# A change to a kernel

A Trainium2 kernel in Tile. Each change is traced through the code before it is run; then its result is given, and at the end why.

## The inputs

From the reference program:

~~~python
D_MODEL = 1024
BATCH = 1
SEQ = 1024
DEPTH = 2
CHUNK = 64
N_EVEN = (DEPTH + 1) // 2
N_ODD = DEPTH // 2
EPS = 1e-6
LRU_WIDTH = D_MODEL // 2
LRU_HEADS = 8
LRU_HEAD_DIM = LRU_WIDTH // LRU_HEADS
LRU_CONV = 4
LRU_C = 8.0
SCONV_WIDTH = D_MODEL // 2
SCONV_K = 3
EVEN_IN = 2 * LRU_WIDTH + 3 * SCONV_WIDTH
SPLIT_EVEN = (LRU_WIDTH, 2 * LRU_WIDTH, 2 * LRU_WIDTH + SCONV_WIDTH, 2 * LRU_WIDTH + 2 * SCONV_WIDTH)
EVEN_MIX = LRU_WIDTH + SCONV_WIDTH
POOL_WIDTH = D_MODEL // 2
POOL_WINDOWS = (2, 4, 8, 16)
POOL_GROUPS = len(POOL_WINDOWS)
POOL_GROUP = POOL_WIDTH // POOL_GROUPS
HGRN_WIDTH = D_MODEL // 2
HGRN_HEADS = 4
HGRN_DK = HGRN_WIDTH // HGRN_HEADS
HGRN_DV = HGRN_WIDTH // HGRN_HEADS
ODD_IN = POOL_WIDTH + 4 * HGRN_WIDTH
SPLIT_ODD = (POOL_WIDTH, POOL_WIDTH + HGRN_WIDTH, POOL_WIDTH + 2 * HGRN_WIDTH, POOL_WIDTH + 3 * HGRN_WIDTH)
ODD_MIX = POOL_WIDTH + HGRN_WIDTH
FFN_DIM = 256 * ((8 * D_MODEL // 3 + 255) // 256)
FFN_K = 3
~~~

The reference program's inputs, by name, type and shape:

~~~text
x: float32 [1, 1024, 1024]
g_mix: float32 [2, 1024]
g_ffn: float32 [2, 1024]
g_final: float32 [1024]
w_in_even: float32 [1, 1024, 2560]
w_out_even: float32 [1, 1024, 1024]
lru_conv_w: float32 [1, 4, 512]
lru_conv_b: float32 [1, 512]
lru_wa: float32 [1, 8, 64, 64]
lru_ba: float32 [1, 512]
lru_wi: float32 [1, 8, 64, 64]
lru_bi: float32 [1, 512]
lru_lambda: float32 [1, 512]
sconv_w: float32 [1, 3, 512]
w_in_odd: float32 [1, 1024, 2560]
w_out_odd: float32 [1, 1024, 1024]
pool_w: float32 [1, 4, 128, 128]
pool_scale: float32 [1, 512]
hgrn_lb_logits: float32 [1, 512]
hgrn_norm_g: float32 [1, 512]
ffn_w_up: float32 [2, 1024, 2816]
ffn_w_gate: float32 [2, 1024, 2816]
ffn_conv_w: float32 [2, 3, 2816]
ffn_conv_b: float32 [2, 2816]
ffn_w_down: float32 [2, 2816, 1024]
~~~

## The kernel

This version passes the check below.

~~~python
from contextlib import ExitStack, nullcontext
import numpy as np
import concourse.bass as bass
import concourse.tile as tile
from concourse import mybir
from concourse.masks import make_identity
from concourse._compat import with_exitstack
F32 = mybir.dt.float32
F32R = mybir.dt.float32r
U8 = mybir.dt.uint8
AF = mybir.ActivationFunctionType
ALU = mybir.AluOpType
P = 128
S = 1024
D = 1024
KT = D // P
FFN = 2816
NF = FFN // P
EPS = 1e-6
WIN = (2, 4, 8, 16)
LEVELS = (1, 2, 4, 8, 16, 32, 64)
CHUNKS = ((11, 11), (9, 9))
KODD = (3, 4, 5, 6, 2, 1, 0, 7)
NEVEN = tuple(t for i in range(4) for t in (i, 4 + i)) + tuple(t for i in range(4) for t in (8 + i, 16 + i, 12 + i))
ORDER = "H0 f2 g0 q1 O0 H1 q3 g1 q2 H2 f3 g2 O1 g3 H3 u2 O2 u3 P2 P3 u1 O3 P1 u0"
YAT = (3, 4, 7, 8)
_PCOLS = [
    ("g_mix", 16), ("g_ffn", 16), ("g_final", 8),
    ("lru_conv_w", 16), ("lru_conv_b", 4), ("lru_ba", 4), ("lru_bi", 4), ("lru_lambda", 4),
    ("sconv_w", 12), ("pool_scale", 4), ("hgrn_lb_logits", 4), ("hgrn_norm_g", 4),
    ("ffn_conv_w", 2 * 3 * NF), ("ffn_conv_b", 2 * NF),
]
PCOL = {}
_o = 0
for _n, _w in _PCOLS:
    PCOL[_n] = _o
    _o += _w
NPC = _o
@with_exitstack
def trunk_kernel(ctx, tc, xT, wie, wout, wio, wv, wug, wdn, wgate, wpool, params, masks, pinv, yT):
    nc = tc.nc
    cpool = ctx.enter_context(tc.tile_pool(name="cpool", bufs=1))
    rawp = ctx.enter_context(tc.tile_pool(name="rawp", bufs=3))
    whp = ctx.enter_context(tc.tile_pool(name="whp", bufs=5))
    qp = ctx.enter_context(tc.tile_pool(name="qp", bufs=41))
    pm = ctx.enter_context(tc.tile_pool(name="pm", bufs=3, space=bass.MemoryType.PSUM))
    pa = ctx.enter_context(tc.tile_pool(name="pa", bufs=2, space=bass.MemoryType.PSUM))
    dp = ctx.enter_context(tc.tile_pool(name="dp", bufs=1, space=bass.MemoryType.DRAM))
    V, A, G, T = nc.vector, nc.scalar, nc.gpsimd, nc.tensor
    prm = cpool.tile([P, NPC], F32, name="prm")
    nc.sync.dma_start(prm, params)
    def pc(name, i):
        c = PCOL[name] + i
        return prm[:, c:c + 1]
    def pcs(name, n):
        c = PCOL[name]
        return prm[:, c:c + n]
    ident = cpool.tile([P, P], F32, name="ident")
    make_identity(nc, ident)
    ones = cpool.tile([P, P], F32, name="ones")
    V.memset(ones, 1.0)
    ones_r = cpool.tile([P, P], F32R, name="ones_r")
    V.tensor_copy(ones_r, ones)
    warm = cpool.tile([P, 8], F32, name="warm")
    A.activation(warm, ones[:, :8], AF.Copy)
    wps = pa.tile([P, 4, P], F32, tag="aux", name="wps")
    for j in range(16):
        T.matmul(wps[:, j % 4, :], ones, ones, start=True, stop=True)
    V.tensor_copy(warm, wps[:, 0, :8])
    mhalf = cpool.tile([P, 8], F32, name="mhalf")
    V.memset(mhalf, -0.5)
    msk = cpool.tile([P, 15, P], U8, name="msk")
    xsp = dp.tile([D, S], F32, name="xsp")
    cnt = [0]
    def uid(s):
        cnt[0] += 1
        return f"{s}_{cnt[0]}"
    def wtile(s):
        return qp.tile([P, S], F32, tag="q", name=uid(s))
    class Halves:
        def __init__(self, s):
            self.t = [qp.tile([P, S], F32R, tag="q", name=uid(s)) for _ in range(2)]
        def __getitem__(self, key):
            p, a, c = key
            return self.t[a][p, c]
    def hltile(s):
        return Halves(s)
    def optile(s):
        return qp.tile([P, 2, 512], F32R, tag="q", name=uid(s))
    def split(dst, src, gcol=None):
        if gcol is None:
            A.activation(dst[:, 0, :], src, AF.Copy)
            V.tensor_tensor(dst[:, 1, :], src, dst[:, 0, :].bitcast(F32), ALU.subtract)
        else:
            A.activation(dst[:, 0, :], src, AF.Identity, scale=gcol)
            V.scalar_tensor_tensor(dst[:, 1, :], src, gcol, dst[:, 0, :].bitcast(F32), ALU.mult, ALU.subtract)
    def split2(dst, sl, src):
        A.activation(dst[:, 0, sl], src, AF.Copy)
        V.tensor_tensor(dst[:, 1, sl], src, dst[:, 0, sl].bitcast(F32), ALU.subtract)
    def rawtile():
        return rawp.tile([P, S], F32, tag="raw", name=uid("raw"))
    def wunit(src, cols):
        raw = rawtile()
        nc.sync.dma_start(raw[:, :cols], src)
        wt = whp.tile([P, 2, 512], F32R, tag="wh", name=uid("wh"))
        split(wt[:, :, :cols], raw[:, :cols])
        return wt
    def block(ws, rhs, parts, evac, prep=None, hooks=None, late=False):
        ps = {}
        nk = sum(parts)
        bounds = []
        k0 = 0
        for pt in parts:
            bounds.append((k0, k0 + pt))
            k0 += pt
        for bi, (k0, k1) in enumerate(bounds):
            if prep is not None:
                for k in range(k0, k1):
                    prep(k)
            for i, w in enumerate(ws):
                if k0 == 0:
                    ps[i] = pm.tile([P, 2, 512], F32, tag="ps", name=uid("ps"))
                if hooks and (bi, i) in hooks:
                    hooks[bi, i]()
                wt = wunit(w[:, k0 * P:k1 * P], (k1 - k0) * P)
                for n in range(2):
                    for k in range(k0, k1):
                        c = slice((k - k0) * P, (k - k0 + 1) * P)
                        for a, b in ((0, 0), (0, 1), (1, 0)):
                            T.matmul(ps[i][:, n, :], wt[:, a, c], rhs[k][:, b, n * 512:(n + 1) * 512],
                                     start=(k == 0 and a == 0 and b == 0), stop=(k == nk - 1 and a == 1))
                if k1 == nk and not late:
                    evac(i, ps[i].rearrange("p a b -> p (a b)"))
        if late:
            for i in range(len(ws)):
                evac(i, ps[i].rearrange("p a b -> p (a b)"))
    def stat_add(ss, i, x):
        if i == 0:
            A.activation(ss[:, :S], x[:, :S], AF.Square)
        else:
            sq = wtile("sq")
            A.activation(sq[:, :S], x[:, :S], AF.Square)
            V.tensor_tensor(ss[:, :S], ss[:, :S], sq[:, :S], ALU.add)
    def norm_cols(ss):
        ms = cpool.tile([P, 8], F32, tag="ms", bufs=2, name=uid("ms"))
        for hf in range(2):
            pt = pa.tile([P, 4, P], F32, tag="aux", name=uid("pst"))
            for j in range(4):
                c = (hf * 4 + j) * P
                T.matmul(pt[:, j, :], ss[:, c:c + P], ones, start=True, stop=True)
            V.tensor_scalar(ms[:, hf * 4:hf * 4 + 4], pt[:, :, 0], 1.0 / D, EPS, ALU.mult, ALU.add)
        rc = cpool.tile([P, 8], F32, tag="rc", bufs=2, name=uid("rc"))
        G.tensor_tensor(rc, ms, mhalf, ALU.pow)
        return rc
    def norm_bcast(rc):
        dg = wtile("dg")
        V.tensor_tensor(dg[:, :S].rearrange("p (a b) -> p a b", b=P), ident[:, None, :].broadcast_to((P, 8, P)),
                        rc[:, :, None].broadcast_to((P, 8, P)), ALU.mult)
        dh = hltile("dh")
        split(dh, dg[:, :S])
        rb = cpool.tile([P, S], F32, tag="rb", name=uid("rb"))
        for hf in range(2):
            sl = slice(hf * 512, hf * 512 + 512)
            pb = pa.tile([P, 512], F32, tag="aux", name=uid("psb"))
            for b in range(2):
                T.matmul(pb, ones_r, dh[:, b, sl], start=(b == 0), stop=(b == 1))
            A.activation(rb[:, sl], pb, AF.Copy)
        return rb
    def load_x(src, i):
        t = wtile("x")
        nc.sync.dma_start(t[:, :S], src[i * P:(i + 1) * P, :])
        return t
    def col4(s):
        return cpool.tile([P, 4], F32, name=s)
    def small_tables():
        lam = pcs("lru_lambda", 4)
        ab, nab, e, den, s1, s2, acc, cc, ncc = (col4(n) for n in
                                               ("ab", "nab", "e1", "den", "s1", "s2", "acc", "cc", "ncc"))
        ec = col4("ec")
        V.memset(ec, float(np.e))
        V.scalar_tensor_tensor(ab, lam, -1.0, lam, ALU.mult, ALU.max)
        V.tensor_scalar(nab, ab, -1.0, 0.0, ALU.mult, ALU.add)
        G.tensor_tensor(e, ec, nab, ALU.pow)
        V.tensor_scalar(den, e, 1.0, 2.0, ALU.mult, ALU.add)
        V.reciprocal(den, den)
        V.tensor_tensor(s1, e, den, ALU.mult)
        V.tensor_tensor(s2, s1, s1, ALU.mult)
        V.memset(acc, 1.0 / 17.0)
        for d in (15, 13, 11, 9, 7, 5, 3, 1):
            V.tensor_tensor(acc, acc, s2, ALU.mult)
            V.tensor_scalar(acc, acc, 1.0, 1.0 / d, ALU.mult, ALU.add)
        V.tensor_tensor(acc, acc, s1, ALU.mult)
        V.tensor_scalar(den, lam, -1.0, 0.0, ALU.mult, ALU.max)
        V.scalar_tensor_tensor(acc, acc, 2.0, den, ALU.mult, ALU.add)
        V.tensor_scalar(cc, acc, 8.0, 0.0, ALU.mult, ALU.add)
        V.tensor_scalar(ncc, acc, -8.0, 0.0, ALU.mult, ALU.add)
        lg = pcs("hgrn_lb_logits", 4)
        d0, pe, pr, lb, ol = (col4(n) for n in ("d0", "pe", "pr", "lb", "ol"))
        V.tensor_tensor(d0, lg, lg, ALU.subtract)
        A.activation(pe, d0, AF.Exp)
        V.reciprocal(pr, pe)
        V.tensor_tensor(pr, pr, pe, ALU.mult)
        V.tensor_tensor(lb, pr, pr, ALU.subtract)
        V.tensor_scalar(ol, lb, -1.0, 1.0, ALU.mult, ALU.add)
        return cc, ncc, lb, ol
    def op(ops, pr, j, src, gcol=None):
        ops[pr, j] = optile("op")
        split(ops[pr, j], src, gcol)
    def build_lo(ops, j, lo, g):
        ta = wtile("ta")
        b12, n1 = ta[:, 0:512], ta[:, 512:S]
        op(ops, 1, j, lo[:, 0:512], g)
        A.activation(b12, lo[:, 512:S], AF.Copy, scale=g)
        V.scalar_tensor_tensor(n1, lo[:, 0:512], g, b12, ALU.mult, ALU.subtract)
        op(ops, 5, j, n1, -1.0)
        return b12, n1
    def build_hi(ops, j, lo_, hi, g2):
        b12, n1 = lo_
        x21, x22 = hi[:, 0:512], hi[:, 512:S]
        tb = wtile("tb")
        t2, t3 = tb[:, 0:512], tb[:, 512:S]
        stt = V.scalar_tensor_tensor
        def s6():
            stt(t2, x22, g2, n1, ALU.mult, ALU.add)
            op(ops, 6, j, t2)
        def s3():
            op(ops, 3, j, x22, g2)
        def s7():
            stt(t3, x22, g2, b12, ALU.mult, ALU.subtract)
            op(ops, 7, j, t3)
        def s2():
            op(ops, 2, j, x21, g2)
        def s4():
            stt(t3, x21, g2, t2, ALU.mult, ALU.subtract)
            op(ops, 4, j, t3)
        return [s6, s3, s7, s2, s4]
    def quad(w1, w2, np_, ops, fin, hooks=None):
        c = np_ * P
        raws = []
        early = tc.high_priority(offset=120) if hooks else nullcontext()
        with early:
            for w in (w1, w2):
                raw = rawtile()
                nc.sync.dma_start(raw[:, :2 * c], w)
                raws += [raw[:, 0:c], raw[:, c:2 * c]]
            a11, a12, a21, a22 = raws
            sa, sb = wtile("sa"), wtile("sb")
            s1, s3, s2, s4 = sa[:, 0:c], sa[:, 512:512 + c], sb[:, 0:c], sb[:, 512:512 + c]
            G.tensor_tensor(s1, a21, a22, ALU.add)
            G.tensor_tensor(s3, a11, a21, ALU.subtract)
            G.tensor_tensor(s2, a22, s3, ALU.subtract)
            G.tensor_tensor(s4, a12, s2, ALU.subtract)
        X = pa.tile([P, 512], F32, tag="aux", name=uid("X"))
        ZY = pm.tile([P, 2, 512], F32, tag="ps", name=uid("ZY"))
        Z, Y = ZY[:, 0, :], ZY[:, 1, :]
        r1, g = wtile("r1"), wtile("g")
        def mm(pr, src, bank, first):
            if hooks and pr in hooks:
                hooks[pr]()
            with tc.high_priority(offset=60) if hooks else nullcontext():
                wt = whp.tile([P, 2, 512], F32R, tag="wh", name=uid("wh"))
                split(wt[:, :, :c], src)
            for j in range(np_):
                for a, b in ((0, 0), (0, 1), (1, 0)):
                    T.matmul(bank, wt[:, a, j * P:j * P + P], ops[pr, j][:, b, :],
                             start=(first and j == 0 and a == 0 and b == 0), stop=(j == np_ - 1 and a == 1),
                             skip_group_check=not first)
        mm(1, a11, X, True)
        A.activation(r1[:, 0:512], X, AF.Copy)
        mm(5, s1, Y, True)
        A.activation(g[:, 0:512], Y, AF.Copy)
        mm(6, s2, X, False)
        A.activation(r1[:, 512:S], X, AF.Copy)
        mm(3, s4, Y, False)
        mm(7, s3, X, False)
        V.tensor_tensor(g[:, 512:S], X, g[:, 0:512], ALU.add)
        mm(2, a12, Z, True)
        V.tensor_tensor(r1, ZY.rearrange("p a b -> p (a b)"), r1, ALU.add)
        mm(4, a22, X, False)
        fin(r1, X, g)
    class Entry:
        def __init__(self, l):
            self.l, self.n, self.x, self.lo, self.ops = l, 0, {}, {}, {}
            self.ss = wtile("ss")
            self.store = [dp.tile([P, S], F32, tag=f"xsd{l}_{n}", name=f"xsd{l}_{n}") for n in range(8)]
        def done(self, n, x):
            nc.sync.dma_start(self.store[n], x)
            self.x[n] = x
            j = n % 4
            g = pc("g_ffn", 8 * self.l + n)
            if n < 4:
                self.lo[n] = build_lo(self.ops, n, x, g)
                self.stat(x)
                return
            steps = build_hi(self.ops, j, self.lo[j], x, g)
            if j == 3:
                self.rest = steps
                return
            for st in steps:
                st()
            self.stat(x)
        def stat(self, x):
            stat_add(self.ss, self.n, x)
            self.n += 1
    def ffn(l, ops, xsd, rb, hooks, last):
        asp = [dp.tile([P, S], F32, tag=f"asp{l}_{f}", name=f"asp{l}_{f}") for f in range(NF)]
        xs = [None] * 8
        def up_gate(f):
            def fin(u, X, g):
                r = rb()
                V.tensor_tensor(u, u, r, ALU.mult)
                V.tensor_tensor(g[:, 0:512], X, r[:, 0:512], ALU.mult)
                V.tensor_tensor(g[:, 512:S], g[:, 512:S], r[:, 512:S], ALU.mult)
                c = wtile("c")
                base = (l * 3) * NF + f
                A.activation(c, u, AF.Identity, scale=pc("ffn_conv_w", base + 2 * NF))
                for d in (2, 1):
                    V.scalar_tensor_tensor(c[:, d:S], u[:, 0:S - d], pc("ffn_conv_w", base + (2 - d) * NF), c[:, d:S],
                                           ALU.mult, ALU.add)
                A.activation(c, c, AF.Gelu_apprx_tanh, bias=pc("ffn_conv_b", l * NF + f))
                V.tensor_tensor(c, c, g, ALU.mult)
                nc.sync.dma_start(asp[f], c)
            quad(wug[l, 0, f], wug[l, 1, f], 4, ops, fin, hooks if f == 0 else None)
        for f in range(NF):
            up_gate(f)
        def load(src, s):
            t = wtile(s)
            nc.sync.dma_start(t, src)
            return t
        def halves(f):
            y = hltile("a")
            split(y, load(asp[f], "al"))
            return y
        f0 = 0
        for nk in CHUNKS[l]:
            ys = [halves(f) for f in range(f0, f0 + nk)]
            cols = slice(f0 * P, (f0 + nk) * P)
            parts = [4] * (nk // 4) + ([nk % 4] if nk % 4 else [])
            for ns in ((0, 4, 1), (5,), (2,), (6,), (3,), (7,)):
                if f0 == 0:
                    for n in ns:
                        xs[n] = load(xsd[n], "x")
                def dacc(i, ps):
                    x = xs[ns[i]]
                    V.tensor_tensor(x, x, ps, ALU.add)
                block([wdn[l, n][:, cols] for n in ns], ys, parts, dacc)
            f0 += nk
        if last:
            wfin = [wdn[l, n][:, f0 * P:NF * P] for n in range(8)]
            final_down(xs, [halves(f) for f in range(f0, NF)], wfin, [down_weights(wfin, 0)])
        return xs
    def down_weights(ws, n2):
        t = hltile("wd")
        for j in range(2):
            w = ws[2 * n2 + j]
            raw = rawtile()
            nc.sync.dma_start(raw[:, :w.shape[1]], w)
            split2(t, slice(j * 512, j * 512 + w.shape[1]), raw[:, :w.shape[1]])
        return t
    def final_down(xs, ys, ws, wts):
        nk = len(ys)
        wts += [down_weights(ws, n2) for n2 in (1, 2, 3)]
        chunks = ((0, 512), (512, 256), (768, 256))
        st = {}
        def mms(ps, n, ks, sl):
            for k in ks:
                o = (n % 2) * 512 + k * P
                for a, b in ((0, 0), (0, 1), (1, 0)):
                    T.matmul(ps, wts[n // 2][:, a, o:o + P], ys[k][:, b, sl],
                             start=(k == 0 and a == 0 and b == 0), stop=(k == nk - 1 and a == 1))
        def acc(c, n, ps):
            c0, w = chunks[c]
            x = xs[n][:, c0:c0 + w]
            V.tensor_tensor(x, x, ps, ALU.add)
            if n == 0:
                st[c] = wtile("ss")
                A.activation(st[c][:, :w], x, AF.Square)
                return
            sq = wtile("sq")
            A.activation(sq[:, :w], x, AF.Square)
            if n == 7:
                st[c, "sq"] = sq
            else:
                V.tensor_tensor(st[c][:, :w], st[c][:, :w], sq[:, :w], ALU.add)
        def rstd1(c):
            nt = chunks[c][1] // P
            pt = pa.tile([P, 4, P], F32, tag="aux", name=uid("pst"))
            for j in range(nt):
                js = slice(j * P, j * P + P)
                T.matmul(pt[:, j, :], st[c][:, js], ones, start=True, stop=False)
                T.matmul(pt[:, j, :], st[c, "sq"][:, js], ones, start=False, stop=True)
            ms = cpool.tile([P, 8], F32, tag="ms", bufs=2, name=uid("ms"))
            V.tensor_scalar(ms[:, :nt], pt[:, :nt, 0], 1.0 / D, EPS, ALU.mult, ALU.add)
            rc = cpool.tile([P, 8], F32, tag="rc", bufs=2, name=uid("rc"))
            G.tensor_tensor(rc[:, :nt], ms[:, :nt], mhalf[:, :nt], ALU.pow)
            st[c, "rc"] = rc
        def rstd2(c):
            w = chunks[c][1]
            rc = st[c, "rc"]
            pb = pa.tile([P, 4, P], F32, tag="aux", name=uid("psb"))
            for j in range(w // P):
                T.matmul(pb[:, j, :], rc[:, j:j + 1].broadcast_to((P, P)), ident, start=True, stop=True)
            pb = pb.rearrange("p a b -> p (a b)")[:, :w]
            st[c, "rb"] = wtile("rb")
            A.activation(st[c, "rb"][:, :w], pb, AF.Copy)
            st[c, "ps"] = pb if c == 2 else st[c, "rb"][:, :w]
        def out(c, n0, nn):
            c0, w = chunks[c]
            y = wtile("y")
            for n in range(n0, n0 + nn):
                x = xs[n][:, c0:c0 + w]
                o = y[:, (n - n0) * w:(n - n0 + 1) * w]
                if (n // 2) % 2 == 0 or c == 2 and n < 6:
                    V.scalar_tensor_tensor(o, x, pc("g_final", n), st[c, "ps"], ALU.mult, ALU.mult)
                else:
                    A.activation(x, x, AF.Copy, scale=pc("g_final", n))
                    G.tensor_tensor(o, x, st[c, "rb"][:, :w], ALU.mult)
            nc.sync.dma_start(yT[n0 * P:(n0 + nn) * P, c0:c0 + w].rearrange("(n p) t -> p n t", p=P),
                              y[:, :nn * w].rearrange("p (n t) -> p n t", t=w))
        sl = slice(0, 512)
        pss = {}
        for n in range(6):
            if n % 2 == 0:
                pss[n // 2] = pm.tile([P, 2, 512], F32, tag="ps", name=uid("ps"))
            mms(pss[n // 2][:, n % 2, :], n, range(nk - 1), sl)
        for n in range(6):
            mms(pss[n // 2][:, n % 2, :], n, (nk - 1,), sl)
            acc(0, n, pss[n // 2][:, n % 2, :])
        for n in (6, 7):
            ps = pm.tile([P, 2, 512], F32, tag="ps", name=uid("ps"))
            mms(ps[:, 0, :], n, range(nk), sl)
            acc(0, n, ps[:, 0, :])
        for c in (1, 2):
            c0, w = chunks[c]
            for n in range(8):
                ps = pm.tile([P, 2, 512], F32, tag="ps", name=uid("ps"))
                if n == 2:
                    rstd1(c - 1)
                if n == 4:
                    rstd2(c - 1)
                mms(ps[:, 0, :w], n, range(nk), slice(c0, c0 + w))
                acc(c, n, ps[:, 0, :w])
                if c == 1 and n >= 4:
                    out(0, n - 4, 1)
                elif c == 2:
                    out(0, 4 + n, 1) if n < 4 else out(1, 2 * n - 8, 2)
        rstd1(2)
        rstd2(2)
        for n in (0, 2, 6, 4):
            out(2, n, 2)
    def out_proj(l, ys, load, entry, hooks=None):
        xs = {}
        def ev(n, ps):
            V.tensor_tensor(xs[n], xs[n], ps, ALU.add)
            entry.done(n, xs[n])
        for ns in ((0, 4, 1), (5,), (2,), (6,), (3,), (7,)):
            for n in ns:
                xs[n] = load(n)
            block([wout[l, n] for n in ns], ys, (4, 4), lambda i, ps: ev(ns[i], ps),
                  hooks=hooks if ns[0] == 0 else None)
    xs, hs = [], []
    rs, tabs = {}, {}
    def he1():
        wraw = wtile("wraw")
        nc.sync.dma_start(wraw[:, :S], wgate)
        tabs["wa"] = hltile("wa")
        split(tabs["wa"], wraw[:, :S])
        tabs["t"] = small_tables()
    def he2():
        rs["r2"] = wtile("r2")
        A.activation(rs["r2"][:, :S], rs["rb"], AF.Square)
    ys = [None] * 8
    st = {}
    def ev_xa(i, ps):
        if i == 0:
            he2()
        rb = rs["rb"]
        xa = wtile("xa")
        V.tensor_tensor(xa, ps, rb, ALU.mult)
        st["xa", i] = xa
    def xa_conv(i):
        xa = st.pop(("xa", i))
        xc = wtile("xc")
        A.activation(xc, xa, AF.Identity, scale=pc("lru_conv_w", 12 + i), bias=pc("lru_conv_b", i))
        for j in range(3):
            d = 3 - j
            V.scalar_tensor_tensor(xc[:, d:S], xa[:, 0:S - d], pc("lru_conv_w", 4 * j + i), xc[:, d:S],
                                   ALU.mult, ALU.add)
        xh = hltile("xch")
        split(xh, xc[:, :S])
        st["xc", i] = xc, xh
    def lru(i):
        xc, xh = st.pop(("xc", i))
        gates = []
        for g, bn in ((0, "lru_ba"), (1, "lru_bi")):
            gt = wtile("gate")
            for n in range(2):
                pg = pa.tile([P, 512], F32, tag="aux", name=uid("pg"))
                o = (g * 4 + i) * P
                for a, b in ((0, 0), (0, 1), (1, 0)):
                    T.matmul(pg, tabs["wa"][:, a, o:o + P], xh[:, b, n * 512:n * 512 + 512],
                             start=(a == 0 and b == 0), stop=(a == 1))
                A.activation(gt[:, n * 512:n * 512 + 512], pg, AF.Sigmoid, bias=pc(bn, i))
            gates.append(gt)
        r, ig = gates
        th = wtile("th")
        A.activation(th[:, :S], r[:, :S], AF.Tanh, scale=tabs["t"][0][:, i:i + 1])
        A.activation(r[:, :S], r[:, :S], AF.Exp, scale=tabs["t"][1][:, i:i + 1])
        V.tensor_tensor(ig[:, :S], ig[:, :S], xc[:, :S], ALU.mult)
        A.activation(xc[:, :S], r[:, :S], AF.Square)
        V.scalar_tensor_tensor(th[:, :S], xc[:, :S], 1.0, th[:, :S], ALU.add, ALU.mult)
        A.activation(th[:, :S], th[:, :S], AF.Sqrt)
        V.memset(th[:, 0:1], 1.0)
        V.tensor_tensor(ig[:, :S], ig[:, :S], th[:, :S], ALU.mult)
        V.tensor_tensor_scan(th[:, :S], r[:, :S], ig[:, :S], 0.0, ALU.mult, ALU.add)
        st["h"] = th
    def ev_ga(i, ps):
        ga = wtile("ga")
        V.tensor_tensor(ga[:, :S], ps, rs["rb"], ALU.mult)
        st["ga", i] = ga
    def ya_out(i):
        ga = st.pop(("ga", i))
        lru(i)
        A.activation(ga[:, :S], ga[:, :S], AF.Gelu_apprx_tanh)
        th = st["h"]
        V.tensor_tensor(th[:, :S], th[:, :S], ga[:, :S], ALU.mult)
        y = hltile("ya")
        split(y, th[:, :S])
        ys[i] = y
    def ev_hb(i, ps):
        t = wtile("hb")
        V.tensor_tensor(t[:, :S], ps, rs["r2"][:, :S], ALU.mult)
        st["hb"] = t
    def ev_cg(i, ps):
        t = st["hb"]
        p = wtile("p")
        V.tensor_tensor(p, ps, t, ALU.mult)
        A.activation(t, p, AF.Identity, scale=pc("sconv_w", 8 + i))
        for j in range(2):
            d = 2 - j
            V.scalar_tensor_tensor(t[:, d:S], p[:, 0:S - d], pc("sconv_w", 4 * j + i), t[:, d:S], ALU.mult, ALU.add)
        V.tensor_tensor(t[:, :S], t[:, :S], rs["rb"], ALU.mult)
    def ev_bg(i, ps):
        t = st["hb"]
        V.tensor_tensor(t[:, :S], ps, t[:, :S], ALU.mult)
        y = hltile("yb")
        split(y, t[:, :S])
        ys[4 + i] = y
    seq = []
    for i in range(4):
        seq += [(ev_xa, i), (ev_ga, i)]
    for i in range(4):
        seq += [(ev_hb, i), (ev_cg, i), (ev_bg, i)]
    seq = [(fn, i, t) for t, (fn, i) in enumerate(seq)]
    head = seq[:3]
    ss0 = wtile("ss")
    ps3 = [pm.tile([P, 2, 512], F32, tag="ps", name=uid("ps")) for _ in head]
    wts = []
    def prep(k):
        x = wtile("x")
        h = hltile("h")
        nh = 2 if k == 0 else 1
        raw = rawtile()
        wt = whp.tile([P, 2, 512], F32R, tag="wh", name=uid("wh"))
        for q in range(nh):
            sl = slice(q * S // nh, (q + 1) * S // nh)
            nc.sync.dma_start(x[:, sl], xT[k * P:(k + 1) * P, sl])
            if q == 0:
                nc.sync.dma_start(raw[:, :384].rearrange("p (t c) -> p t c", c=P),
                                  wie[0:3, :, k * P:(k + 1) * P].rearrange("t p c -> p t c"))
                A.activation(wt[:, 0, :384], raw[:, :384], AF.Copy)
            A.activation(h[:, 0, sl], x[:, sl], AF.Identity, scale=pc("g_mix", k))
            if q == 0:
                V.tensor_tensor(wt[:, 1, :384], raw[:, :384], wt[:, 0, :384].bitcast(F32), ALU.subtract)
            V.scalar_tensor_tensor(h[:, 1, sl], x[:, sl], pc("g_mix", k), h[:, 0, sl].bitcast(F32),
                                   ALU.mult, ALU.subtract)
        xs.append(x)
        hs.append(h)
        wts.append(wt)
    def head_mm(k, i):
        for n in range(2):
            for a, b in ((0, 0), (0, 1), (1, 0)):
                T.matmul(ps3[i][:, n, :], wts[k][:, a, i * P:i * P + P], hs[k][:, b, n * 512:n * 512 + 512],
                         start=(k == 0 and a == 0 and b == 0), stop=(k == KT - 1 and a == 1))
    prep(0)
    prep(1)
    for k in range(KT):
        if k + 2 < KT:
            prep(k + 2)
        for m in {5: (5, 6), 6: (7,), 7: ()}.get(k, (k,)):
            stat_add(ss0, m, xs[m])
        for i in range(3):
            if k == KT - 2 and i == 0:
                rs["rc"] = norm_cols(ss0)
            if k == KT - 1 and i == 2:
                rs["rb"] = norm_bcast(rs["rc"])
                he1()
            head_mm(k, i)
    for i in range(3):
        head[i][0](head[i][1], ps3[i].rearrange("p a b -> p (a b)"))
    xa_conv(0)
    xa_conv(1)
    cc, ncc, lb, ol = tabs["t"]
    for fn, i, t in seq[3:]:
        block([wie[t]], hs, (4, 4), lambda _, ps: fn(i, ps))
        if fn is ev_xa:
            xa_conv(i)
        if t in YAT:
            ya_out(YAT.index(t))
    def ffn_layer(l, entry, last=False):
        box = {}
        def h1():
            box["rc"] = norm_cols(entry.ss)
        def h2():
            box["rb"] = norm_bcast(box["rc"])
        s6, s3, s7, s2, s4 = entry.rest
        def last_stat():
            s7()
            entry.stat(entry.x[7])
        def cols():
            s2()
            h1()
        hooks = {5: s6, 6: s3, 3: last_stat, 7: cols, 2: s4, 4: h2}
        return ffn(l, entry.ops, entry.store, lambda: box["rb"], hooks, last)
    entry = Entry(0)
    out_proj(0, ys, lambda n: load_x(xT, n), entry)
    xs = ffn_layer(0, entry)
    def pairs(t):
        return t[:, :S].rearrange("p (c o t) -> p c o t", o=2, t=P)
    def parts(t):
        v = t.rearrange("p (c o t) -> p c o t", o=2, t=P)
        return v[:, :, 0, :], v[:, :, 1, ::-1]
    hs = []
    ss = wtile("ss")
    for i in range(KT):
        h = hltile("h")
        g = pc("g_mix", KT + i)
        for o in range(2):
            xv = parts(xs[i][:, :S])[o]
            hi, lo = (pairs(h[:, a, :])[:, :, o, :] for a in range(2))
            A.activation(hi, xv, AF.Identity, scale=g)
            V.scalar_tensor_tensor(lo, xv, g, hi.bitcast(F32), ALU.mult, ALU.subtract)
        hs.append(h)
    for i in range(KT):
        sq = ss if i == 0 else wtile("sq")
        for o in range(2):
            A.activation(pairs(sq)[:, :, o, :], parts(xs[i][:, :S])[o], AF.Square)
        if i > 0:
            V.tensor_tensor(ss[:, :S], ss[:, :S], sq[:, :S], ALU.add)
    for i in range(8):
        nc.sync.dma_start(xsp[i * P:(i + 1) * P, :], xs[i][:, :S])
    wp_sb = cpool.tile([P, 4, P], F32, tag="gw", name="wp_sb")
    nc.sync.dma_start(wp_sb, wpool)
    pinv_sb = cpool.tile([P, 4, 16], F32, name="pinv_sb")
    nc.sync.dma_start(pinv_sb, pinv)
    for j0, j1 in ((0, 8), (8, 15)):
        mf = wtile("mf")
        nc.sync.dma_start(mf[:, :(j1 - j0) * P], masks[:, j0 * P:j1 * P])
        V.tensor_copy(msk[:, j0:j1, :], mf[:, :(j1 - j0) * P].rearrange("p (a b) -> p a b", b=P))
    od = {}
    def ho1():
        od["rc"] = norm_cols(ss)
    def ho2():
        od["rb"] = norm_bcast(od["rc"])
    vt = []
    def vslice(c, hd):
        o = (c % 2) * 512 + hd * P
        return vt[c // 2][:, o:o + P]
    ys = [None] * 8
    hst = {}
    def ev_q(i, ps):
        q = wtile("q")
        rp = od["rb"].rearrange("p (c o t) -> p c o t", o=2, t=P)
        pp = ps.rearrange("p (c o t) -> p c o t", o=2, t=P)
        for o in range(2):
            V.tensor_tensor(pairs(q)[:, :, 1 - o, :], pp[:, :, o, :], rp[:, :, o, :], ALU.mult)
        hst[i, "q"] = q
    def ev_f(i, ps):
        z = wtile("fz")
        V.tensor_tensor(z[:, :S], ps, od["rb"], ALU.mult)
        f = wtile("f")
        A.activation(f[:, :S], z[:, :S], AF.Sigmoid)
        A.activation(z[:, :S], z[:, :S], AF.Sigmoid, scale=-1.0)
        V.tensor_scalar(f[:, :S], f[:, :S], ol[:, i:i + 1], lb[:, i:i + 1], ALU.mult, ALU.add)
        V.tensor_scalar(z[:, :S], z[:, :S], ol[:, i:i + 1], 0.0, ALU.mult, ALU.add)
        hst[i, "f"] = f
        hst[i, "k"] = z
    def ev_g(i, ps):
        g = wtile("g")
        V.tensor_tensor(g[:, :S], ps, od["rb"], ALU.mult)
        sg = wtile("sg")
        A.activation(sg[:, :S], g[:, :S], AF.Sigmoid)
        V.scalar_tensor_tensor(g[:, :S], g[:, :S], pc("hgrn_norm_g", i), sg[:, :S], ALU.mult, ALU.mult)
        hst[i, "g"] = g
    def hgrn(hd):
        q, f, kl = (hst.pop((hd, n)) for n in "qfk")
        qr = wtile("qr")
        qp, fp, rp, kp = pairs(q), pairs(f), pairs(qr), pairs(kl)
        for o in range(2):
            V.tensor_tensor(rp[:, :, 1 - o, :], qp[:, :, 1 - o, :], fp[:, :, o, :], ALU.mult)
        at = wtile("at")
        ap = pairs(at)
        G.memset(at[:, :S], 0.0)
        def tile_of(t, c, odd_first=False):
            c = c ^ 1 if odd_first else c
            return t[:, c * P:c * P + P]
        for hf in range(2):
            pl = pa.tile([P, 4, P], F32, tag="aux", name=uid("pl"))
            for j in range(4):
                c = hf * 4 + j
                T.matmul(pl[:, j, :], tile_of(kl, c), tile_of(q, c, True), start=True, stop=True)
            dst = at[:, hf * 512:hf * 512 + 512].rearrange("p (a b) -> p a b", b=P)
            V.copy_predicated(dst, msk[:, 14, None, :].broadcast_to((P, 4, P)), pl)
        ft = wtile("ft")
        mt = wtile("mt")
        fcur = f[:, :S]
        off = 0
        def halves(x, h):
            return x.rearrange("p c (b z i) -> p c b z i", z=2, i=h)
        for li, h in enumerate(LEVELS):
            nt = P // h
            m = mt[:, (li % 2) * 512:(li % 2) * 512 + 512].rearrange("p (c t) -> p c t", t=P)
            m5 = halves(m, h)
            k5 = [halves(kp[:, :, o, :], h) for o in range(2)]
            r5 = [halves(rp[:, :, 1 - o, :], h) for o in range(2)]
            f5 = fcur.rearrange("p (c o b z) -> p c o b z", c=4, o=2, z=2)
            for o in range(2):
                V.tensor_copy(m5[:, :, :, o, :], k5[o][:, :, :, o, :])
            pl = pa.tile([P, 4, P], F32, tag="aux", name=uid("pl"))
            for c in range(4):
                r = qr[:, c * 2 * P:(c + 1) * 2 * P]
                r = bass.AP(tensor=r.tensor, offset=r.offset,
                            ap=[list(r.ap[0]), [2 * h, nt // 2], [h + P, 2], [1, h]])
                T.matmul(pl[:, c, :], m[:, c, :], r, start=True, stop=True)
            for o in range(2):
                V.copy_predicated(ap[:, :, o, :], msk[:, 2 * li + o, None, :].broadcast_to((P, 4, P)), pl)
                fb = [f5[:, :, o, :, z, None].broadcast_to((P, 4, nt // 2, h)) for z in range(2)]
                x = r5[o][:, :, :, 1 - o, :]
                V.tensor_tensor(x, x, fb[o], ALU.mult)
                x = k5[o][:, :, :, o, :]
                V.tensor_tensor(x, x, fb[1 - o], ALU.mult)
            nb = S // (2 * h)
            f2 = fcur.rearrange("p (b two) -> p b two", two=2)
            fn = ft[:, off:off + nb]
            V.tensor_tensor(fn, f2[:, :, 0], f2[:, :, 1], ALU.mult)
            fcur = fn
            off += nb
        ktr = wtile("ktr")
        for hf in range(2):
            pl = pa.tile([P, 4, P], F32, tag="aux", name=uid("pk"))
            for j in range(4):
                c = slice((hf * 4 + j) * P, (hf * 4 + j + 1) * P)
                T.transpose(pl[:, j, :], kl[:, c], ident)
            A.activation(ktr[:, hf * 512:hf * 512 + 512], pl.rearrange("p a b -> p (a b)"), AF.Copy)
        sst = wtile("sst")
        for hf in range(2):
            pl = pa.tile([P, 4, P], F32, tag="aux", name=uid("pu"))
            js = range(4) if hf == 0 else range(3)
            for j in js:
                c = hf * 4 + j
                T.matmul(pl[:, j, :], ktr[:, c * P:c * P + P], vslice(c, hd), start=True, stop=True)
            for j in js:
                c = hf * 4 + j
                dst = sst[:, (c + 1) * P:(c + 2) * P] if c < 7 else None
                if c == 0:
                    A.activation(dst, pl[:, j, :], AF.Copy)
                else:
                    V.scalar_tensor_tensor(dst, sst[:, c * P:c * P + P], fcur[:, c:c + 1], pl[:, j, :],
                                           ALU.mult, ALU.add)
        o = wtile("o")
        sq = wtile("sqo")
        for hf in range(2):
            po = pa.tile([P, 4, P], F32, tag="aux", name=uid("po"))
            for j in range(4):
                c = hf * 4 + j
                T.matmul(po[:, j, :], at[:, c * P:c * P + P], vslice(c, hd), start=True, stop=(c == 0))
                if c > 0:
                    T.matmul(po[:, j, :], tile_of(qr, c, True), sst[:, c * P:c * P + P], start=False, stop=True)
            A.activation(o[:, hf * 512:hf * 512 + 512], po.rearrange("p a b -> p (a b)"), AF.Copy)
        A.activation(sq[:, :S], o[:, :S], AF.Square)
        ms = cpool.tile([P, 8], F32, tag="ms", bufs=2, name=uid("ms"))
        V.tensor_reduce(ms, sq[:, :S].rearrange("p (a b) -> p a b", b=P), mybir.AxisListType.X, ALU.add)
        V.tensor_scalar(ms, ms, 1.0 / P, EPS, ALU.mult, ALU.add)
        rr = cpool.tile([P, 8], F32, tag="rr", bufs=2, name=uid("rr"))
        G.tensor_tensor(rr, ms, mhalf, ALU.pow)
        o3 = o[:, :S].rearrange("p (a b) -> p a b", b=P)
        V.tensor_tensor(o3, o3, rr[:, :, None].broadcast_to((P, 8, P)), ALU.mult)
        hst[hd, "o"] = o
    def hgrn_out(hd):
        o, g = hst.pop((hd, "o")), hst.pop((hd, "g"))
        ydt = wtile("ydt")
        for hf in range(2):
            po = pa.tile([P, 4, P], F32, tag="aux", name=uid("pt"))
            for j in range(4):
                c = hf * 4 + j
                T.transpose(po[:, j, :], o[:, c * P:c * P + P], ident)
            gp = g[:, hf * 512:hf * 512 + 512].rearrange("p (c o t) -> p c o t", o=2, t=P)
            po = po.rearrange("p (c o) t -> p c o t", o=2)
            dp_ = parts(ydt[:, hf * 512:hf * 512 + 512])
            for o2 in range(2):
                V.tensor_tensor(dp_[o2], po[:, :, o2, :], gp[:, :, o2, :], ALU.mult)
        y = hltile("yd")
        split(y, ydt[:, :S])
        ys[KODD.index(4 + hd)] = y
    def ev_u(i, ps):
        win = WIN[i]
        u = wtile("pu")
        rp = od["rb"].rearrange("p (c o t) -> p c o t", o=2, t=P)
        pp = ps.rearrange("p (c o t) -> p c o t", o=2, t=P)
        for o in range(2):
            V.tensor_tensor(parts(u[:, :S])[o], pp[:, :, o, :], rp[:, :, o, :], ALU.mult)
        cur = u
        d = 1
        while d < win:
            nx = wtile("pl")
            V.tensor_copy(nx[:, :d], cur[:, :d])
            V.tensor_tensor(nx[:, d:S], cur[:, d:S], cur[:, 0:S - d], ALU.add)
            cur = nx
            d *= 2
        V.tensor_tensor(cur[:, :16], cur[:, :16], pinv_sb[:, i, :], ALU.mult)
        V.scalar_tensor_tensor(cur[:, 16:S], cur[:, 16:S], 1.0 / win, u[:, 16:S], ALU.mult, ALU.subtract)
        V.tensor_tensor(cur[:, :16], cur[:, :16], u[:, :16], ALU.subtract)
        hst["pool", i] = cur
    def pool_mm(i):
        cur = hst.pop(("pool", i))
        y = hltile("yc")
        for n in range(2):
            sl = slice(n * 512, n * 512 + 512)
            pg = pa.tile([P, 512], F32, tag="aux", name=uid("pp"))
            T.matmul(pg, wp_sb[:, i, :], cur[:, sl], start=True, stop=True)
            A.activation(y[:, 0, sl], pg, AF.Copy, scale=pc("pool_scale", i))
            V.scalar_tensor_tensor(y[:, 1, sl], pg, pc("pool_scale", i), y[:, 0, sl].bitcast(F32),
                                   ALU.mult, ALU.subtract)
        ys[KODD.index(i)] = y
    def run(fn, i, t):
        block([wio[t]], hs, (4, 4), lambda _, ps: fn(i, ps))
    head = ((ev_f, 0, 8), (ev_q, 0, 4), (ev_f, 1, 9))
    block([wio[t] for _, _, t in head], hs, (4, 4), lambda i, ps: head[i][0](head[i][1], ps),
          hooks={(0, 2): ho1, (1, 1): ho2}, late=True)
    wvh = []
    for k2 in range(4):
        t = hltile("wv")
        for j in range(2):
            raw = rawtile()
            nc.sync.dma_start(raw[:, :512], wv[:, 2 * k2 + j, :])
            split2(t, slice(j * 512, j * 512 + 512), raw[:, :512])
        wvh.append(t)
    vt += [wtile("v") for _ in range(4)]
    pv = {}
    for tts in ((0, 1, 2), (3,)):
        for k0, k1 in ((0, 4), (4, 8)):
            for t2 in tts:
                if k0 == 0:
                    pv[t2] = pm.tile([P, 2, 512], F32, tag="ps", name=uid("ps"))
                for q in range(2):
                    tsl = slice((2 * t2 + q) * P, (2 * t2 + q + 1) * P)
                    for k in range(k0, k1):
                        for a, b in ((0, 0), (0, 1), (1, 0)):
                            T.matmul(pv[t2][:, q, :], hs[k][:, a, tsl],
                                     wvh[k // 2][:, b, (k % 2) * 512:(k % 2) * 512 + 512],
                                     start=(k == 0 and a == 0 and b == 0), stop=(k == 7 and a == 1))
                if k1 == 8:
                    for q in range(2):
                        A.activation(vt[t2][:, q * 512:q * 512 + 512], pv[t2][:, q, :], AF.Copy,
                                     scale=od["rc"][:, 2 * t2 + q:2 * t2 + q + 1])
    step = {"q": lambda i: run(ev_q, i, 4 + i), "f": lambda i: run(ev_f, i, 8 + i), "g": lambda i: run(ev_g, i, 12 + i),
            "u": lambda i: run(ev_u, i, i), "H": hgrn, "O": hgrn_out, "P": pool_mm}
    for w in ORDER.split():
        step[w[0]](int(w[1]))
    entry = Entry(1)
    out_proj(1, ys, lambda n: load_x(xsp, n), entry, {(0, 2): lambda: pool_mm(0)})
    ffn_layer(1, entry, True)
def _layout(inp):
    a = {k: np.asarray(v) for k, v in inp.items()}
    f = np.float32
    def tiles(w):
        k, n = w.shape
        return np.ascontiguousarray(w.reshape(k // P, P, n // P, P).transpose(2, 1, 0, 3)).reshape(n // P, P, k)
    out = {}
    out["xT"] = np.ascontiguousarray(a["x"][0].T)
    out["wie"] = tiles(a["w_in_even"][0])[list(NEVEN)]
    out["wout"] = np.stack([tiles(a["w_out_even"][0]),
                            tiles(a["w_out_odd"][0].reshape(KT, P, D)[list(KODD)].reshape(D, D))])
    wo = a["w_in_odd"][0]
    out["wio"] = tiles(np.concatenate([wo[:, :1536], wo[:, 2048:]], axis=1))
    out["wv"] = np.ascontiguousarray(wo[:, 1536:2048].reshape(KT, P, 512).transpose(1, 0, 2))
    out["wug"] = np.stack([np.stack([tiles(a["ffn_w_up"][l]), tiles(a["ffn_w_gate"][l])]) for l in range(2)])
    out["wdn"] = np.stack([tiles(a["ffn_w_down"][l]) for l in range(2)])
    g = np.zeros((P, 2, 4, P), f)
    for gi, nm in enumerate(("lru_wa", "lru_wi")):
        w = a[nm][0]
        for h in range(8):
            o = (h % 2) * 64
            g[o:o + 64, gi, h // 2, o:o + 64] = w[h]
    out["wgate"] = g.reshape(P, 8 * P)
    out["wpool"] = np.ascontiguousarray(a["pool_w"][0].transpose(1, 0, 2))
    cols = [a[n].reshape(-1, P).T for n, _ in _PCOLS]
    out["params"] = np.ascontiguousarray(np.concatenate(cols, axis=1))
    s = np.arange(P)[:, None]
    t = np.arange(P)[None, :]
    m = np.zeros((P, 15, P), f)
    for li, h in enumerate(LEVELS):
        m[:, 2 * li] = (s // (2 * h) == t // (2 * h)) & ((s // h) % 2 == 0) & ((t // h) % 2 == 1)
        m[:, 2 * li + 1] = m[:, 2 * li].T
    m[:, 14] = s == t
    out["masks"] = m.reshape(P, 15 * P)
    pi = np.zeros((P, 4, 16), f)
    for i, w in enumerate(WIN):
        pi[:, i] = (f(1.0) / np.minimum(np.arange(1, 17), w).astype(f))[None]
    out["pinv"] = pi
    return out
_INS = ["xT", "wie", "wout", "wio", "wv", "wug", "wdn", "wgate", "wpool", "params", "masks", "pinv"]
def kernel(**inputs):
    import concourse.bacc as _bacc
    from concourse.bass_utils import run_bass_kernel_spmd as _run
    lay = _layout(inputs)
    nc = _bacc.Bacc("TRN2", target_bir_lowering=False, num_devices=1)
    arrays, args = {}, []
    for name in _INS:
        a = lay[name]
        arrays[f"in_{name}_dram"] = a
        args.append(nc.dram_tensor(f"in_{name}_dram", a.shape, mybir.dt.from_np(a.dtype), kind="ExternalInput").ap())
    args.append(nc.dram_tensor("out_0_dram", (D, S), F32, kind="ExternalOutput").ap())
    with tile.TileContext(nc) as tc:
        trunk_kernel(tc, *args)
    r = _run(nc, [arrays], core_ids=[0])
    return np.ascontiguousarray(r.results[0]["out_0_dram"].T)[None]
~~~

## The check

Each version is built for the chip and then run in the instruction-level simulator with its race detector on. The run must end, and the outputs must be finite and agree with the reference within bounds. A version can fail by a data race, a semaphore race, a deadlock, NaN or inf, wrong values, a read of memory that it has not written, or a refusal by the build. The simulator fills memory that was never written with NaN and refuses most reads of bytes that still belong to an earlier tile. Tile gives a tile its slot at its first write; tiles of one tag take their slots in the order in which the code first writes them, while other ready work may be reordered; a deadlock over slots is found when the kernel is built.

## Change 1, to the kernel above

~~~diff
--- before.py
+++ after.py
@@ -40,9 +40,10 @@
 def trunk_kernel(ctx, tc, xT, wie, wout, wio, wv, wug, wdn, wgate, wpool, params, masks, pinv, yT):
     nc = tc.nc
     cpool = ctx.enter_context(tc.tile_pool(name="cpool", bufs=1))
-    rawp = ctx.enter_context(tc.tile_pool(name="rawp", bufs=3))
+    rawp = ctx.enter_context(tc.tile_pool(name="rawp", bufs=6))
     whp = ctx.enter_context(tc.tile_pool(name="whp", bufs=5))
-    qp = ctx.enter_context(tc.tile_pool(name="qp", bufs=41))
+    hp = ctx.enter_context(tc.tile_pool(name="hp", bufs=26))
+    wp = ctx.enter_context(tc.tile_pool(name="wp", bufs=15))
     pm = ctx.enter_context(tc.tile_pool(name="pm", bufs=3, space=bass.MemoryType.PSUM))
     pa = ctx.enter_context(tc.tile_pool(name="pa", bufs=2, space=bass.MemoryType.PSUM))
     dp = ctx.enter_context(tc.tile_pool(name="dp", bufs=1, space=bass.MemoryType.DRAM))
@@ -76,17 +77,20 @@
         cnt[0] += 1
         return f"{s}_{cnt[0]}"
     def wtile(s):
-        return qp.tile([P, S], F32, tag="q", name=uid(s))
+        return wp.tile([P, S], F32, tag="w", name=uid(s))
     class Halves:
         def __init__(self, s):
-            self.t = [qp.tile([P, S], F32R, tag="q", name=uid(s)) for _ in range(2)]
+            self.t = [hp.tile([P, S], F32R, tag="h", name=uid(s)) for _ in range(2)]
         def __getitem__(self, key):
             p, a, c = key
             return self.t[a][p, c]
     def hltile(s):
         return Halves(s)
-    def optile(s):
-        return qp.tile([P, 2, 512], F32R, tag="q", name=uid(s))
+    class Pair(Halves):
+        def __init__(self, *t):
+            self.t = t
+    def optile(s, pool, tag):
+        return pool.tile([P, 2, 512], F32R, tag=tag, name=uid(s))
     def split(dst, src, gcol=None):
         if gcol is None:
             A.activation(dst[:, 0, :], src, AF.Copy)
@@ -98,7 +102,7 @@
         A.activation(dst[:, 0, sl], src, AF.Copy)
         V.tensor_tensor(dst[:, 1, sl], src, dst[:, 0, sl].bitcast(F32), ALU.subtract)
     def rawtile():
-        return rawp.tile([P, S], F32, tag="raw", name=uid("raw"))
+        return rawp.tile([P, 512], F32, tag="raw", name=uid("raw"))
     def wunit(src, cols):
         raw = rawtile()
         nc.sync.dma_start(raw[:, :cols], src)
@@ -204,7 +208,7 @@
         V.tensor_scalar(ol, lb, -1.0, 1.0, ALU.mult, ALU.add)
         return cc, ncc, lb, ol
     def op(ops, pr, j, src, gcol=None):
-        ops[pr, j] = optile("op")
+        ops[pr, j] = optile("op", *((wp, "w") if pr in (2, 4) and j == 3 else (hp, "h")))
         split(ops[pr, j], src, gcol)
     def build_lo(ops, j, lo, g):
         ta = wtile("ta")
@@ -234,15 +238,15 @@
             stt(t3, x21, g2, t2, ALU.mult, ALU.subtract)
             op(ops, 4, j, t3)
         return [s6, s3, s7, s2, s4]
-    def quad(w1, w2, np_, ops, fin, hooks=None):
+    def quad(w1, w2, np_, ops, fin, hooks=None, freed=None):
         c = np_ * P
         raws = []
-        early = tc.high_priority(offset=120) if hooks else nullcontext()
+        early = nullcontext() if hooks else nullcontext()
         with early:
             for w in (w1, w2):
-                raw = rawtile()
-                nc.sync.dma_start(raw[:, :2 * c], w)
-                raws += [raw[:, 0:c], raw[:, c:2 * c]]
+                for q in range(2):
+                    raws.append(rawtile()[:, 0:c])
+                    nc.sync.dma_start(raws[-1], w[:, q * c:(q + 1) * c])
             a11, a12, a21, a22 = raws
             sa, sb = wtile("sa"), wtile("sb")
             s1, s3, s2, s4 = sa[:, 0:c], sa[:, 512:512 + c], sb[:, 0:c], sb[:, 512:512 + c]
@@ -257,7 +261,7 @@
         def mm(pr, src, bank, first):
             if hooks and pr in hooks:
                 hooks[pr]()
-            with tc.high_priority(offset=60) if hooks else nullcontext():
+            with nullcontext() if hooks else nullcontext():
                 wt = whp.tile([P, 2, 512], F32R, tag="wh", name=uid("wh"))
                 split(wt[:, :, :c], src)
             for j in range(np_):
@@ -265,6 +269,8 @@
                     T.matmul(bank, wt[:, a, j * P:j * P + P], ops[pr, j][:, b, :],
                              start=(first and j == 0 and a == 0 and b == 0), stop=(j == np_ - 1 and a == 1),
                              skip_group_check=not first)
+            if freed and pr != 4:
+                freed()
         mm(1, a11, X, True)
         A.activation(r1[:, 0:512], X, AF.Copy)
         mm(5, s1, Y, True)
@@ -320,20 +326,26 @@
                 A.activation(c, c, AF.Gelu_apprx_tanh, bias=pc("ffn_conv_b", l * NF + f))
                 V.tensor_tensor(c, c, g, ALU.mult)
                 nc.sync.dma_start(asp[f], c)
-            quad(wug[l, 0, f], wug[l, 1, f], 4, ops, fin, hooks if f == 0 else None)
-        for f in range(NF):
-            up_gate(f)
+            quad(wug[l, 0, f], wug[l, 1, f], 4, ops, fin, hooks if f == 0 else None,
+                 (lambda: first.append(halves(len(first)))) if False else None)
         def load(src, s):
             t = wtile(s)
             nc.sync.dma_start(t, src)
             return t
         def halves(f):
-            y = hltile("a")
-            split(y, load(asp[f], "al"))
-            return y
+            al = hp.tile([P, S], F32, tag="h", name=uid("al"))
+            nc.gpsimd.dma_start(al, asp[f])
+            hi = hp.tile([P, S], F32R, tag="h", name=uid("a"))
+            A.activation(hi, al, AF.Copy)
+            V.tensor_tensor(al.bitcast(F32R), al, hi.bitcast(F32), ALU.subtract)
+            return Pair(hi, al.bitcast(F32R))
+        first = []
+        for f in range(NF):
+            up_gate(f)
         f0 = 0
         for nk in CHUNKS[l]:
-            ys = [halves(f) for f in range(f0, f0 + nk)]
+            ys = first + [halves(f) for f in range(f0 + len(first), f0 + nk)]
+            first = []
             cols = slice(f0 * P, (f0 + nk) * P)
             parts = [4] * (nk // 4) + ([nk % 4] if nk % 4 else [])
             for ns in ((0, 4, 1), (5,), (2,), (6,), (3,), (7,)):
~~~

### Trace

1. The diff, hunk by hunk.
- Pools: `rawp` goes from 3 to 6 buffers. `qp` (41) is replaced by `hp` (26) and `wp` (15).
- `wtile` uses `wp` tag "w". `Halves` takes two tiles of `hp` tag "h". `Pair` is new. `optile` takes its pool and tag.
- `rawtile` shrinks to [P, 512].
- `op` puts (2,3) and (4,3) in "w" and every other op in "h".
- `quad` loads four raws, loses both priority raises, and gains `freed`.
- `ffn` passes `freed` as None (`if False`). `halves` loads `al` on the gpsimd queue into an "h" tile and writes the low half in place. `ys` is built from `first` plus the rest.

2. Space. 41 slots of 4096 bytes become 26 + 15 = 41 of the same size. Raw tiles were 3 × 4096 = 12288 bytes and are now 6 × 2048 = 12288. The total does not change.

3. Does any raw user exceed 512 columns? `wunit` takes at most 4 × 128 = 512. `prep` takes 384 and the wv loop 512. `down_weights` sees `f0*P:NF*P` with f0 = 18, so 4 × 128 = 512. `quad` has c = 512, and `w[:, q * c:(q + 1) * c]` gives columns 0:512 and 512:1024, which match the former a11, a12 and a21, a22. All of these fit. Four raws are live in one quad, and six slots exist.

4. Tag "h" through the even mixer. `hs` holds 16, `wa` 2, xch0 and xch1 4: 22. When xch3 is written, the live tiles are hs 16, wa 2, xch2 and xch3 4, ya0 and ya1 4: exactly 26. ya2 then takes the slots of xch2, whose matmuls precede it. After ya3 the count is 16 + 8 = 24, and yb0 makes 26.
At t = 13, yb1 needs two more while `hs` is still read up to t = 19. Does that lock? The evacuations `ev_hb`, `ev_cg` and `ev_bg` write "w" tiles and free PSUM without touching yb1. The matmuls of t = 14 to 19 therefore proceed, `hs` is released, and yb1 gets its slots. This is a stall only.

5. `out_proj(0)`: ys holds 16 "h". After the block (0, 4, 1), the ops number 2 + 5 + 2 = 9, making 25. At n = 5, op(6,1) makes 26 and op(3,1) waits for ys. Can the blocks for 2, 6, 3 and 7 finish? Live "w" tiles would be ss, x5, ta1, tb5, x2, ta2, x6, tb6, x3, ta3, x7, which is 11, plus one or two `sq`. That is within 15. `ev` adds into x and releases PSUM, so ys is read to the end and its 16 slots return. No cycle forms here.

6. How many "h" slots do the finished ops hold? There are seven products (1, 5, 6, 3, 7, 2, 4) times four j, so 28 tiles. `(wp, "w") if pr in (2, 4) and j == 3` removes two. 26 remain in "h", and `hp` has 26 buffers. Each `ops[pr, j]` is read by `mm` in every `quad`, f = 0 to 21, so none is released before its matmul of f = 21.

7. Is any other "h" tile first written between those ops and f = 21? The hooks at f = 0 run in `mm` order. At 5, s6 writes op(6,3). At 6, s3 writes op(3,3). At 3, s7 writes op(7,3), which is the 26th "h" op. At 7, s2 writes op(2,3) in "w" and `norm_cols` runs, which takes no "h" tile. At 2, s4 writes op(4,3) in "w". At 4, `h2` calls `norm_bcast`, which contains `dh = hltile("dh")`. `Halves.__init__` now draws two tiles of tag "h". The live count would be 28 against 26.

8. Can dh precede the ops in slot order? Tiles of one tag are first written in code order, and dh comes after op(7,3), so all 26 ops take their slots first. The first half, `split(dh, dg[:, :S])`, needs a slot that only an op's release can supply, and that release needs the f = 21 matmuls.

9. Can f = 21 be reached without dh? `rb` is written from `pb`, whose matmuls read `dh`. `fin` for f = 0 reads `r = rb()`, and `V.tensor_tensor(g[:, 0:512], X, r[:, 0:512], ALU.mult)` is the last read of X. X is a tile of `pa` tag "aux", which has two slots. X of f = 0 stays held. In code order `pb` also comes after X of f = 0 and takes the other slot; it cannot be written without dh. X of f = 1 follows `pb` in the tag, so f = 1 never starts its first matmul. The r1 and g tiles are held as well. The cycle is dh → release of an op → matmuls of f = 21 → an aux slot → `fin` of f = 0 → rb → dh. Neither reordering nor the lost priorities opens it, because every edge is data or slot occupancy.

10. Did the earlier `norm_bcast` in the head fit? There `hs` 16 plus dh 2 is 18, so it fits. In the old shared pool, the 28 ops and dh made 30 of 41, which left 11 for the rest.

11. `halves`. The DMA of `al` reads `asp[f]` on the gpsimd queue after the sync-queue store; Tile tracks that dependence and orders it by semaphore. No cast occurs, since both sides are F32. `V.tensor_tensor(al.bitcast(F32R), al, hi.bitcast(F32), ALU.subtract)` writes exactly over its input. The Trainium skill (VectorE: DVE Perf Modes) gives `tensor_tensor` no 2-port mode, so one ascending pass with identical addresses reads each element before replacing it. `Pair` indexes the two tiles as `Halves` does. A chunk of 11 needs 22 "h" slots. `freed` is None, so `if freed and pr != 4` never fires.

12. `bitcast` is called on whole tiles here, where earlier code called it on slices. The code calls `rearrange` on whole tiles, which suggests the same view behaviour, but the deciding lines of the builder are not printed. A refusal there is a small possibility.

13. Weighing. The slot cycle in layer 0's first `quad` holds on every schedule: 26 permanent ops fill `hp`, and the two dh tiles are needed before any op can be freed. It arises when the slots are assigned at build time, before any simulated value. The only rival is the whole-tile bitcast during tracing. The forecast is a deadlock over slots of tag "h".

Verdict before the run: it deadlocks (chance of passing: 4 in 100).

### Result

The version deadlocked.

~~~text
DeadlockException: Deadlock detected!
Tile raw_363_2701 (needed by I-2702, InstDMACopy from kernel.py::249) is waiting for a slot of tag 'raw' of pool 'rawp' (bufs=6); all of that tag's slots are held by raw_343_2559, raw_344_2561, raw_345_2563, raw_346_2565, raw_361_2697, raw_362_2699.
Tile dh_336_2521 (needed by I-2523, InstActivation from kernel.py::96) is waiting for a slot of tag 'h' of pool 'hp' (bufs=26); all of that tag's slots are held by op_239_1859, op_240_1864, op_244_1901, op_245_1904, op_246_1908, op_247_1911, op_248_1915, op_253_1953, op_254_1958, op_263_2029, op_264_2032, op_265_2036, op_266_2039, op_267_2043, op_276_2113, op_277_2118, op_286_2189, op_287_2192, op_288_2196, op_289_2199, op_290_2203, op_299_2273, op_300_2278, op_320_2405, op_322_2424, op_324_2444.
If the tiles on a line above must be live at the same time, raise bufs= for their tag or give some of them another tag.
  line 936, in kernel: with tile.TileContext(nc) as tc:
~~~

## Trying a fix

Steps 6 to 9 found it. The 26 names from op_239_1859 to op_324_2444 are their 26 permanent ops in `hp`; dh_336_2521 is the first half in `norm_bcast` under `h2`. raw_363_2701, of f = 2, is stuck behind it. A repair must give both halves slots outside "h".

~~~diff
--- before.py
+++ after.py
@@ -157,9 +157,9 @@
         G.tensor_tensor(rc, ms, mhalf, ALU.pow)
         return rc
-    def norm_bcast(rc):
+    def norm_bcast(rc, pool=hp, tag="h"):
         dg = wtile("dg")
         V.tensor_tensor(dg[:, :S].rearrange("p (a b) -> p a b", b=P), ident[:, None, :].broadcast_to((P, 8, P)),
                         rc[:, :, None].broadcast_to((P, 8, P)), ALU.mult)
-        dh = hltile("dh")
+        dh = Pair(*(pool.tile([P, S], F32R, tag=tag, name=uid("dh")) for _ in range(2)))
         split(dh, dg[:, :S])
         rb = cpool.tile([P, S], F32, tag="rb", name=uid("rb"))
@@ -625,5 +625,5 @@
             box["rc"] = norm_cols(entry.ss)
         def h2():
-            box["rb"] = norm_bcast(box["rc"])
+            box["rb"] = norm_bcast(box["rc"], wp, "w")
         s6, s3, s7, s2, s4 = entry.rest
         def last_stat():
~~~

Both FFN layers now take dh from "w". Even if nothing is released early, ss, ta, x7, tb, sa, sb, r1, g, sq, two ops, dg and two dh make 14 of 15. Space is unchanged. The main risk is the odd mixer, which the failed build did not schedule: its "w" count peaks near 14, and O3 must wait for `hs`, which u0 can still release. A pass is more likely than another deadlock. Chance of passing: 78 in 100.

The patched version passed the check.

The run confirms that moving both `dh` tiles to "w" breaks the cycle and that layer 1 and the odd mixer fit too; the patched version was not run on a chip. It cures the fault and gives up two "w" slots in each FFN prologue. "A repair must give both halves slots outside "h"" is false: two more "h" slots, or two more ops in "w", would also answer the count. The other `norm_bcast` calls need no mending.

## Why change 1 failed

The rule is in the code and the message: tiles that must be live together may not outnumber the `bufs` of their tag. Before the change the ops and `dh` drew on one pool, `qp`, and made 28 + 2 = 30 of its 41 slots, so both halves of `dh` found slots while every op stayed live. The split took that shared margin away.

On a chip. The build stops while the instructions are being ordered, so no program exists and nothing reaches a chip.

The trace in hindsight. The verdict before the run was right, and by the right cause: steps 6 and 7 decided it.

Step 9 is false where it says `pb` "takes the other slot". An unwritten tile takes no slot; X of f = 1 is blocked because `pb` must be written before it within the tag. So its claim that "every edge is data or slot occupancy" is false too: one edge is the order of first writes within the aux tag. The cycle stands.

Step 12 rested on unprinted builder lines. The patched version keeps both `al.bitcast(F32R)` uses and passes, which settles that doubt, and likewise the in-place subtraction of step 11 in the simulator. The stalls of steps 4 and 5 were stalls only: the waiting `dh` and the last three op holders are first written in `ffn`, past both places, while the other 23 were written during `out_proj(0)`.

To carry over. When one shared tag is split into two, count for each new tag the most tiles that must be live at once: those held through a loop, and with them the tiles that the loop's code, its hooks and its helpers need at the same time, such as `dh` in `norm_bcast`.
